# A change to a kernel

A Trainium2 kernel in Tile. Each change is traced through the code before it is run; then its result is given, and at the end why.

## The inputs

From the reference program:

~~~python
D_MODEL = 1024
BATCH = 1
SEQ = 1024
DEPTH = 2
N_META = 16
MIX_WIDTH = D_MODEL
DIFF_WIDTH = MIX_WIDTH // 2
FOX_WIDTH = MIX_WIDTH - DIFF_WIDTH
DIFF_QK_DIM = 64
DIFF_V_DIM = 2 * DIFF_QK_DIM
DIFF_HEADS = DIFF_WIDTH // DIFF_V_DIM
FOX_HEAD_DIM = 64
FOX_HEADS = FOX_WIDTH // FOX_HEAD_DIM
ROPE_THETA = 10000.0
Q_BLOCK = 128
NORM_EPS = 1e-6
SPLITS = (DIFF_HEADS * 2 * DIFF_QK_DIM, DIFF_HEADS * 2 * DIFF_QK_DIM, DIFF_WIDTH, DIFF_WIDTH,
          FOX_WIDTH, FOX_WIDTH, FOX_WIDTH, FOX_WIDTH, FOX_HEADS)
PROJ_WIDTH = sum(SPLITS)
kernel_name = 'hymba_diff_fox_hybrid'
_drawn_inputs = setup_inputs
def setup_inputs(seed: int = 0) -> dict:
    key = jax.random.key(seed)
    ks = jax.random.split(key, 14)
    f32 = jnp.float32
    x = jax.random.normal(ks[0], (BATCH, SEQ, D_MODEL), f32)
    meta_tokens = jax.random.normal(ks[1], (N_META, D_MODEL), f32)
    norm_g = 1.0 + 0.02 * jax.random.normal(ks[2], (DEPTH, D_MODEL), f32)
    w_in = jax.random.normal(ks[3], (DEPTH, D_MODEL, PROJ_WIDTH), f32) * D_MODEL ** -0.5
    b_forget = (jnp.linspace(1.0, 6.0, FOX_HEADS, dtype=f32)[None, :]
                + 0.1 * jax.random.normal(ks[4], (DEPTH, FOX_HEADS), f32))
    lam_q1 = 0.1 * jax.random.normal(ks[5], (DEPTH, DIFF_QK_DIM), f32)
    lam_k1 = 0.1 * jax.random.normal(ks[6], (DEPTH, DIFF_QK_DIM), f32)
    lam_q2 = 0.1 * jax.random.normal(ks[7], (DEPTH, DIFF_QK_DIM), f32)
    lam_k2 = 0.1 * jax.random.normal(ks[8], (DEPTH, DIFF_QK_DIM), f32)
    subln_g = 1.0 + 0.02 * jax.random.normal(ks[9], (DEPTH, DIFF_WIDTH), f32)
    w_out = jax.random.normal(ks[10], (DEPTH, MIX_WIDTH, D_MODEL), f32) * MIX_WIDTH ** -0.5
    final_g = 1.0 + 0.02 * jax.random.normal(ks[11], (D_MODEL,), f32)
    return {'x': x, 'meta_tokens': meta_tokens, 'norm_g': norm_g, 'w_in': w_in,
            'b_forget': b_forget, 'lam_q1': lam_q1, 'lam_k1': lam_k1, 'lam_q2': lam_q2,
            'lam_k2': lam_k2, 'subln_g': subln_g, 'w_out': w_out, 'final_g': final_g}
def setup_inputs(seed=0):
    import zlib
    import numpy as np
    out = dict(_drawn_inputs(seed))
    spreads = {}
    factors = {'norm_g': 2.963, 'subln_g': 6.469, 'final_g': 2.827}
    for name, (base, spread) in spreads.items():
        noise = np.random.default_rng([zlib.crc32(name.encode()), seed]).standard_normal(out[name].shape)
        drawn = base * np.exp(spread * noise) if base else spread * noise
        out[name] = __import__('jax').numpy.asarray(drawn.astype(out[name].dtype))
    for name, factor in factors.items():
        out[name] = (out[name] * factor).astype(out[name].dtype)
    return out
~~~

## The kernel

This version passes the check below.

~~~python
import math
from contextlib import ExitStack
import numpy as np
import concourse.bass as bass
import concourse.tile as tile
from concourse import mybir
from concourse.masks import make_identity
from concourse.mybir import AxisListType as AX
from concourse._compat import with_exitstack
F32 = mybir.dt.float32
F32R = mybir.dt.float32r
BF16 = mybir.dt.bfloat16
I32 = mybir.dt.int32
AF = mybir.ActivationFunctionType
ALU = mybir.AluOpType
P = 128
NM = 16
SEQ = 1024
L = NM + SEQ
D = 1024
KT = D // P
NB = SEQ // P
NEG = -1.0e30
EPS = 1e-6
DEPTH = 2
ST = 3
NE = 5
NES = 2
TLS = False
MW = 456
WRQ = 1
WRB = 3
PSB = (2, 3, 2, 1)
Z_AT = {0: [0], 1: [1], 2: [2], 3: [3], 7: [4, 5, 6, 7]}
def bcast_rows(ap, n):
    return bass.AP(tensor=ap.tensor, offset=ap.offset, ap=[[0, n]] + list(ap.ap))
@with_exitstack
def hybrid_kernel(ctx: ExitStack, tc: tile.TileContext, x, meta, norm_g, w_in, b_forget,
                  lam_q1, lam_k1, lam_q2, lam_k2, subln_g, w_out, final_g, cos_t, sin_t, out):
    nc = tc.nc
    PS = bass.MemoryType.PSUM
    x2 = x[0]
    out2 = out[0]
    const = ctx.enter_context(tc.tile_pool(name="const", bufs=1))
    wp = ctx.enter_context(tc.tile_pool(name="wp", bufs=3))
    vp = ctx.enter_context(tc.tile_pool(name="vp", bufs=2))
    stk = ctx.enter_context(tc.tile_pool(name="stk", bufs=2))
    big = ctx.enter_context(tc.tile_pool(name="big", bufs=4))
    ptp = ctx.enter_context(tc.tile_pool(name="ptp", bufs=2))
    sm = ctx.enter_context(tc.tile_pool(name="sm", bufs=6))
    dr = ctx.enter_context(tc.tile_pool(name="dr", bufs=1, space=bass.MemoryType.DRAM))
    ps_j = ctx.enter_context(tc.tile_pool(name="ps_j", bufs=PSB[0], space=PS))
    ps_s = ctx.enter_context(tc.tile_pool(name="ps_s", bufs=PSB[1], space=PS))
    ps_t = ctx.enter_context(tc.tile_pool(name="ps_t", bufs=PSB[2], space=PS))
    ps_o = ctx.enter_context(tc.tile_pool(name="ps_o", bufs=PSB[3], space=PS))
    def f32(ap):
        return ap.bitcast(F32) if ap.dtype == F32R else ap
    def dma(dst, src):
        nc.sync.dma_start(out=f32(dst), in_=f32(src))
    def pj(nm="pj"):
        return ps_j.tile([P, 512], F32, name=nm, tag="pj")
    def pss():
        return ps_s.tile([P, 512], F32, name="pss")
    def pt():
        return ps_t.tile([P, 512], F32, name="pt")
    def po():
        return ps_o.tile([P, 512], F32, name="po")
    def st(name):
        return big.tile([P, L], F32, name=name, tag="st", bufs=ST)
    def et(name, w=L):
        if w <= NM + 2 * P:
            return big.tile([P, NM + 2 * P], F32, name=name, tag="es", bufs=NES)
        return big.tile([P, L], F32, name=name, tag="e", bufs=NE)
    def q2t(name, dt=F32R):
        return big.tile([P, L], dt, name=name, tag="q2", bufs=2)
    ident = const.tile([P, P], F32, name="ident")
    make_identity(nc, ident)
    mask = const.tile([P, MW], BF16, name="mask")
    nc.gpsimd.memset(mask, 0.0)
    nc.gpsimd.affine_select(out=mask, in_=mask, compare_op=ALU.is_ge, fill=NEG, base=MW - P,
                            pattern=[[-1, MW]], channel_multiplier=1)
    onesr = const.tile([P, P], F32R, name="onesr")
    nc.vector.memset(onesr.bitcast(F32), 1.0)
    ones = onesr.bitcast(F32)
    rawm_d = const.tile([P, 96], F32, name="rawm_d")
    nc.vector.memset(rawm_d, 0.0)
    XTh = const.tile([P, KT, L], F32R, name="XTh")
    XTl = const.tile([P, KT, L], F32R, name="XTl")
    h1 = dr.tile([L, D], F32, name="h1")
    ms = [dr.tile([P, L], F32, name=f"ms{j}") for j in range(8)]
    augq = dr.tile([4, 8, L], F32, name="augq")
    augk = dr.tile([4, 8, L], F32, name="augk")
    fx = dr.tile([8, L], F32, name="fx")
    nlam = const.tile([P, DEPTH], F32, name="nlam")
    gsc = const.tile([P, DEPTH, 4], F32, name="gsc")
    bft = const.tile([8, DEPTH], F32, name="bft")
    lams = const.tile([P, 2, DEPTH], F32, name="lams")
    def setup_scalars():
        dma(bft, b_forget.rearrange("l h -> h l"))
        dma(gsc, subln_g.rearrange("l (h p) -> p l h", p=P))
        lamv = big.tile([P, 4, DEPTH, 64], F32, name="lamv", tag="st", bufs=ST)
        for i, v in enumerate((lam_q1, lam_k1, lam_q2, lam_k2)):
            dma(lamv[:, i], bcast_rows(v, P))
        lamp = big.tile([P, 2, DEPTH, 64], F32, name="lamp", tag="st", bufs=ST)
        nc.vector.tensor_tensor(out=lamp, in0=lamv[:, 0::2], in1=lamv[:, 1::2], op=ALU.mult)
        nc.vector.tensor_reduce(out=lams, in_=lamp, axis=AX.X, op=ALU.add)
        nc.scalar.activation(lams, lams, AF.Exp)
        nc.vector.tensor_tensor(out=nlam, in0=lams[:, 1], in1=lams[:, 0], op=ALU.subtract)
        for l in range(DEPTH):
            li = 0.8 - 0.6 * math.exp(-0.3 * l)
            nc.vector.tensor_scalar(out=nlam[:, l:l + 1], in0=nlam[:, l:l + 1], scalar1=-li, scalar2=None, op0=ALU.add)
            nc.vector.tensor_scalar(out=gsc[:, l], in0=gsc[:, l], scalar1=0.5 * (1.0 - li), scalar2=None, op0=ALU.mult)
        for name, val, dst in (("negrow", -1.0, augq[0:2]), ("onerow", 1.0, augk[2:4])):
            row = big.tile([8, L], F32, name=name, tag="st", bufs=ST)
            nc.gpsimd.memset(row, val)
            for r in range(2):
                dma(dst[r], row)
    def blk(b):
        return (0, NM) if b == 0 else (NM + P * (b - 1), P)
    def rsqrt(dst, v, n, m, tmp):
        iy = dst[:n, :m].bitcast(I32)
        nc.vector.tensor_scalar(out=iy, in0=v[:n, :m].bitcast(I32), scalar1=1, scalar2=None,
                                op0=ALU.logical_shift_right)
        nc.vector.tensor_scalar(out=iy, in0=iy, scalar1=-1.0, scalar2=1597463007.0, op0=ALU.mult, op1=ALU.add)
        for _ in range(3):
            nc.vector.scalar_tensor_tensor(out=tmp[:n, :m], in0=dst[:n, :m], scalar=-0.5, in1=dst[:n, :m],
                                           op0=ALU.mult, op1=ALU.mult)
            nc.vector.tensor_tensor(out=tmp[:n, :m], in0=tmp[:n, :m], in1=v[:n, :m], op=ALU.mult)
            nc.vector.scalar_tensor_tensor(out=dst[:n, :m], in0=tmp[:n, :m], scalar=1.5, in1=dst[:n, :m],
                                           op0=ALU.add, op1=ALU.mult)
    def rms_stats(hbs, junk):
        ss = sm.tile([P, 4, 4], F32, name="ss", tag="ss", bufs=2)
        m = len(hbs)
        rows = max(n for _, n in hbs)
        if any(n < rows for _, n in hbs):
            nc.vector.memset(ss[:, 0], 1.0)
        for c, (hb, n) in enumerate(hbs):
            nc.scalar.activation(junk[c][:n], hb[:n], AF.Square, accum_out=ss[:n, 0, c:c + 1])
        nc.vector.tensor_scalar(out=ss[:rows, 1, :m], in0=ss[:rows, 0, :m], scalar1=1.0 / D, scalar2=EPS,
                                op0=ALU.mult, op1=ALU.add)
        rsqrt(ss[:, 2], ss[:, 1], rows, m, ss[:, 3])
        return [ss[:, 2, c:c + 1] for c in range(m)]
    def rms_apply(hb, n, r, gb, dst, on_pool=False):
        if on_pool:
            nc.scalar.mul(dst[:n], hb[:n], r[:n])
            nc.gpsimd.tensor_tensor(out=dst[:n], in0=dst[:n], in1=gb[:n], op=ALU.mult)
        else:
            nc.vector.scalar_tensor_tensor(out=dst[:n], in0=hb[:n], scalar=r[:n], in1=gb[:n],
                                           op0=ALU.mult, op1=ALU.mult)
    def put_ut(b, u):
        t0, n = blk(b)
        for a in range(2):
            ps = pt()
            psv = ps[:, :4 * n].rearrange("p (k t) -> p k t", k=4)
            for k in range(4):
                nc.tensor.transpose(psv[:, k], u[:n, (4 * a + k) * P:(4 * a + k + 1) * P], ident[:n, :n])
            hv = XTh[:, 4 * a:4 * a + 4, t0:t0 + n]
            nc.scalar.copy(hv, psv)
            nc.vector.tensor_tensor(out=XTl[:, 4 * a:4 * a + 4, t0:t0 + n], in0=psv,
                                    in1=hv.bitcast(F32), op=ALU.subtract)
    def load_w(l, col):
        his, los = [], []
        for hf in range(4 // WRQ):
            raw = wp.tile([P, 2 * WRQ, P], F32, name="wraw", tag="wraw", bufs=WRB)
            kr = 256 * WRQ
            dma(raw, w_in[l, kr * hf:kr * hf + kr, col:col + P].rearrange("(k p) c -> p k c", p=P))
            for qt in range(WRQ):
                r = raw[:, 2 * qt:2 * qt + 2]
                hi = wp.tile([P, 2, P], F32R, name="whi", tag="whi", bufs=6)
                nc.gpsimd.tensor_scalar(out=hi, in0=r, scalar1=1.0, scalar2=1.0, op0=ALU.mult, op1=ALU.mult)
                lo = wp.tile([P, 2, P], F32R, name="wlo", tag="wlo", bufs=6)
                nc.gpsimd.tensor_tensor(out=lo, in0=r, in1=hi.bitcast(F32), op=ALU.subtract)
                his.append(hi)
                los.append(lo)
        return his, los
    CH_ALL = [(0, 348), (348, 346), (694, 346)]
    CH_REAL = [(NM, 342), (NM + 342, 342), (NM + 684, 340)]
    CH_BLK = [(0, NM + 2 * P), (NM + 2 * P, 3 * P), (NM + 5 * P, 3 * P)]
    late = []
    def run_late():
        while late:
            late.pop(0)()
    def proj(l, col, chunks, evac):
        his, los = load_w(l, col)
        for t0, n in chunks:
            ps = pj(f"pj_{l}_{col}")
            cnt = 0
            for k in range(KT):
                hi, lo = his[k // 2][:, k % 2, :], los[k // 2][:, k % 2, :]
                for w, xx in ((hi, XTh), (lo, XTh), (hi, XTl)):
                    nc.tensor.matmul(ps[:, :n], lhsT=w, rhs=xx[:, k, t0:t0 + n],
                                     start=(cnt == 0), stop=(cnt == 23))
                    cnt += 1
            run_late()
            evac(ps, t0, n)
            yield 24 * n / 2370.0
    def forget(l):
        raw = wp.tile([P, KT, 8], F32, name="wf", tag="wraw", bufs=WRB)
        dma(raw, w_in[l, :, 4096:4104].rearrange("(k p) c -> p k c", p=P))
        A, B = [], []
        for qt in range(4):
            a = wp.tile([P, 2, P], F32R, name="wfa", tag="whi", bufs=6)
            b = wp.tile([P, 2, P], F32R, name="wfb", tag="wlo", bufs=6)
            nc.gpsimd.memset(a.bitcast(F32), 0.0)
            nc.gpsimd.memset(b.bitcast(F32), 0.0)
            r = raw[:, 2 * qt:2 * qt + 2]
            nc.vector.tensor_copy(a[:, :, 0:8], r)
            nc.vector.tensor_tensor(out=a[:, :, 32:40], in0=r, in1=a[:, :, 0:8].bitcast(F32), op=ALU.subtract)
            nc.vector.tensor_copy(b[:, :, 32:40], r)
            A.append(a)
            B.append(b)
        for t0, n in CH_ALL:
            ps = pj()
            cnt = 0
            for kk in range(KT):
                for w, xx in ((A, XTh), (B, XTl)):
                    nc.tensor.matmul(ps[:, :n], lhsT=w[kk // 2][:, kk % 2, :], rhs=xx[:, kk, t0:t0 + n],
                                     start=(cnt == 0), stop=(cnt == 15))
                    cnt += 1
            e = big.tile([P, 384], F32, name="fe", tag="ck", bufs=2)
            nc.scalar.copy(e[0:8, :n], ps[32:40, :n])
            nc.vector.scalar_tensor_tensor(out=e[0:8, :n], in0=ps[0:8, :n], scalar=bft[:, l:l + 1],
                                           in1=e[0:8, :n], op0=ALU.add, op1=ALU.add)
            dma(fx[:, t0:t0 + n], e[0:8, :n])
            yield 16 * n / 2370.0
        NS = L // 16
        F = big.tile([P, NM + 2 * P], F32, name="fg", tag="es", bufs=NES)
        X, E, T, G = (F[:, i * NS:(i + 1) * NS] for i in range(4))
        off = F[:, 4 * NS:4 * NS + 1]
        tri = big.tile([P, NM + 2 * P], F32, name="tri", tag="es", bufs=NES)[:, 0:P]
        tri3 = tri.rearrange("p (a b) -> p a b", b=16)
        nc.gpsimd.memset(tri, 1.0)
        for base, pat, cm in ((-1, [[16, 8], [1, 16]], -1), (0, [[-16, 8], [0, 16]], 1), (15, [[16, 8], [0, 16]], -1)):
            nc.gpsimd.affine_select(out=tri3, in_=tri3, compare_op=ALU.is_ge, fill=0.0, base=base,
                                    pattern=pat, channel_multiplier=cm)
        dma(X, fx.rearrange("h (s j) -> (h s) j", j=NS))
        nc.scalar.activation(E, X, AF.Abs)
        nc.scalar.activation(E, E, AF.Exp, scale=-1.0)
        nc.vector.tensor_scalar(out=T, in0=E, scalar1=1.0, scalar2=None, op0=ALU.add)
        nc.scalar.activation(G, T, AF.Ln)
        nc.vector.tensor_scalar(out=T, in0=T, scalar1=-1.0, scalar2=None, op0=ALU.add)
        nc.vector.tensor_tensor(out=E, in0=E, in1=T, op=ALU.subtract)
        nc.scalar.activation(T, G, AF.Exp, scale=-1.0)
        nc.vector.tensor_tensor(out=E, in0=E, in1=T, op=ALU.mult)
        nc.vector.tensor_tensor(out=E, in0=E, in1=G, op=ALU.add)
        nc.vector.scalar_tensor_tensor(out=X, in0=X, scalar=0.0, in1=E, op0=ALU.min, op1=ALU.subtract)
        nc.vector.tensor_tensor_scan(out=G, data0=ones[:, 0:NS], data1=X, initial=0.0, op0=ALU.mult, op1=ALU.add)
        ps = pt()
        nc.tensor.matmul(ps[:, 0:1], lhsT=tri, rhs=G[:, NS - 1:NS], start=True, stop=True)
        nc.vector.tensor_copy(off, ps[:, 0:1])
        nc.vector.tensor_scalar(out=X, in0=G, scalar1=off, scalar2=None, op0=ALU.add)
        ch, cl = E.bitcast(F32R), T.bitcast(F32R)
        nc.vector.tensor_copy(ch, X)
        nc.vector.tensor_tensor(out=cl, in0=X, in1=ch.bitcast(F32), op=ALU.subtract)
        for dst, src in ((augq[2], ch), (augq[3], cl), (augk[0], ch), (augk[1], cl)):
            dma(dst.rearrange("h (s j) -> (h s) j", j=NS), src)
        yield 0.0
    class Unit:
        pass
    def unit_cols(j):
        base = (128 * j) if j < 4 else (2048 + 128 * (j - 4))
        return base, base + 512, base + 1024, base + 1536
    def unit_proj(l, j, U, tabs):
        diff = j < 4
        cq, ck, cv, _ = unit_cols(j)
        tq = 0 if l == 0 else NM
        ch_q = CH_ALL if l == 0 else CH_REAL
        U.diff, U.j, U.l, U.tq = diff, j, l, tq
        lowhalf, tophalf = slice(0, 64), slice(64, 128)
        halves = (lowhalf, tophalf)
        def project(col, chunks, t_lo, scale, split):
            if not diff:
                def ev(ps, t0, n):
                    split(ps, 0, scale, t0, n)
                yield from proj(l, col, chunks, ev)
                return
            raw = st("raw")
            def ev(ps, t0, n):
                nc.scalar.activation(raw[:, t0:t0 + n], ps[:, :n], AF.Copy, scale=scale)
            yield from proj(l, col, chunks, ev)
            sw = st("sw")
            for a, b in ((0, 32), (32, 0), (64, 96), (96, 64)):
                dma(sw[a:a + 32, t_lo:], raw[b:b + 32, t_lo:])
            nc.vector.tensor_tensor(out=raw[:, t_lo:], in0=raw[:, t_lo:], in1=tabs[0][:, t_lo:], op=ALU.mult)
            nc.gpsimd.tensor_tensor(out=sw[:, t_lo:], in0=sw[:, t_lo:], in1=tabs[1][:, t_lo:], op=ALU.mult)
            nc.vector.tensor_tensor(out=raw[:, t_lo:], in0=raw[:, t_lo:], in1=sw[:, t_lo:], op=ALU.add)
            split(raw, t_lo, 1.0, t_lo, L - t_lo)
        def sub(dst, src, scale, hi):
            if scale == 1.0:
                nc.vector.tensor_tensor(out=dst, in0=src, in1=hi.bitcast(F32), op=ALU.subtract)
            else:
                nc.vector.scalar_tensor_tensor(out=dst, in0=src, scalar=scale, in1=hi.bitcast(F32),
                                               op0=ALU.mult, op1=ALU.subtract)
        def hi_part(dst, src, scale):
            if scale == 1.0:
                nc.scalar.copy(dst, src)
            else:
                nc.scalar.activation(dst, src, AF.Copy, scale=scale)
        U.K1 = [stk.tile([P, L], F32R, name=f"k{m}") for m in range(2)]
        def split_k(src, c0, scale, t0, n):
            for m in range(2):
                x = src[halves[m], c0:c0 + n]
                hi = U.K1[m][halves[m], t0:t0 + n]
                hi_part(hi, x, scale)
                sub(U.K1[m][halves[1 - m], t0:t0 + n], x, scale, hi)
        yield from project(ck, CH_ALL, 0, 1.0, split_k)
        U.Qa = [stk.tile([P, L], F32R, name=f"qa{m}") for m in range(2)]
        ql = stk.tile([P, L], F32R, name="ql", tag="ql")
        def split_q(src, c0, scale, t0, n):
            for m in range(2):
                x = src[halves[m], c0:c0 + n]
                hi = U.Qa[m][halves[m], t0:t0 + n]
                hi_part(hi, x, scale)
                sub(ql[halves[m], t0:t0 + n], x, scale, hi)
        yield from project(cq, ch_q, tq, 0.125, split_q)
        for m in range(2):
            dma(U.Qa[m][halves[1 - m], tq:], U.Qa[m][halves[m], tq:])
        if diff:
            U.Qb = [ql[halves[m]] for m in range(2)]
            U.Kb = [U.K1[m][halves[m]] for m in range(2)]
        else:
            U.Qb, U.Kb = [], []
            for m in range(2):
                k2, q2 = q2t("k2"), st("q2").bitcast(F32R)
                dma(k2[0:64], U.K1[m][halves[m]])
                dma(k2[64:68], augk[:, 2 * (j - 4) + m])
                dma(q2[0:64, tq:], ql[halves[m], tq:])
                dma(q2[64:68, tq:], augq[:, 2 * (j - 4) + m, tq:])
                U.Qb.append(q2[0:68])
                U.Kb.append(k2[0:68])
        V = vp.tile([P, NB, 2, P], F32R, name="V")
        V4 = V.rearrange("p b a (c d) -> p b (a c) d", d=64)
        Vm = vp.tile([96, 2, P], F32R, name="Vm")
        def evv(ps, t0, n):
            vr = big.tile([P, 384], F32, name="vr", tag="ck", bufs=2)
            nc.scalar.activation(vr[:, :n], ps[:, :n], AF.Copy, scale=1.0 if diff else 0.5)
            late.append(lambda: transpose_v(vr, t0, n))
        def transpose_v(vr, t0, n):
            tok = t0
            if t0 == 0:
                rm3 = rawm_d.rearrange("p (r c) -> p r c", r=3)
                for r in ((0, 1, 2) if diff else (0, 1)):
                    nc.vector.tensor_copy(rm3[:, r, 0:NM], vr[:, 0:NM])
                ps = pj("vt")
                nc.tensor.transpose(ps[0:96, 0:P], rawm_d, ident)
                if diff:
                    nc.scalar.copy(Vm[:, 0, :], ps[0:96, 0:P])
                    nc.vector.tensor_tensor(out=Vm[32:64, 0, :], in0=ps[32:64, 0:P],
                                            in1=Vm[32:64, 0, :].bitcast(F32), op=ALU.subtract)
                else:
                    Vm4 = Vm.rearrange("p a (c d) -> p (a c) d", d=64)
                    src = ps[0:96, 0:P].rearrange("p (m d) -> p m d", m=2)
                    nc.scalar.copy(Vm4[:, 0::3, :], src)
                    nc.vector.tensor_tensor(out=Vm4[:, 1:3, :], in0=src, in1=Vm4[:, 0::3, :].bitcast(F32),
                                            op=ALU.subtract)
                tok = NM
            b0 = (tok - NM) // P
            nb = (t0 + n - tok) // P
            ps = pj("vt")
            for b in range(nb):
                o = tok + b * P - t0
                nc.tensor.transpose(ps[:, b * P:(b + 1) * P], vr[:, o:o + P], ident)
            if diff:
                hv, lv = V[:, b0:b0 + nb, 0, :], V[:, b0:b0 + nb, 1, :]
                src = ps[:, :nb * P].rearrange("p (b d) -> p b d", d=P)
            else:
                hv, lv = V4[:, b0:b0 + nb, 0::3, :], V4[:, b0:b0 + nb, 1:3, :]
                src = ps[:, :nb * P].rearrange("p (b m d) -> p b m d", m=2, d=64)
            nc.scalar.copy(hv, src)
            nc.vector.tensor_tensor(out=lv, in0=src, in1=hv.bitcast(F32), op=ALU.subtract)
        yield from proj(l, cv, CH_BLK, evv)
        U.V, U.Vm = V, Vm
        if j == 0 or j > 4:
            run_late()
    def unit_gate(l, U, from_dram):
        tq = U.tq
        cz = unit_cols(U.j)[3]
        if from_dram:
            OT = big.tile([P, L], F32, name="otl", tag="ot", bufs=2)
            dma(OT[:, tq:], ms[U.j][:, tq:])
        else:
            OT = U.OT
        def evz(ps, t0, n):
            gt = big.tile([P, 384], F32, name="gt", tag="ck", bufs=2)
            nc.scalar.activation(gt[:, :n], ps[:, :n], AF.Tanh, scale=0.5)
            nc.vector.scalar_tensor_tensor(out=gt[:, :n], in0=gt[:, :n], scalar=1.0,
                                           in1=ps[:, :n], op0=ALU.add, op1=ALU.mult)
            nc.vector.tensor_tensor(out=OT[:, t0:t0 + n], in0=OT[:, t0:t0 + n], in1=gt[:, :n], op=ALU.mult)
        yield from proj(l, cz, CH_ALL if l == 0 else CH_REAL, evz)
        dma(ms[U.j][:, tq:], OT[:, tq:])
    def scores(U, m, i):
        t = NM + P * i
        W = NM + P * (i + 1)
        if W <= 512:
            chs = [(0, W)]
        elif W <= 1024:
            chs = [(0, W // 2), (W // 2, W // 2)]
        else:
            chs = [(0, 348), (348, 346), (694, 346)]
        s = sm.tile([P, 8], F32, name="sst", tag="sst", bufs=8)
        E = et("E", W)
        nch = len(chs)
        pts = []
        for c, (c0, n) in enumerate(chs):
            ps = pss()
            nn = max(n, 256)
            nc.tensor.matmul(ps[:, :nn], lhsT=U.Qa[m][:, t:t + P], rhs=U.K1[m][:, c0:c0 + nn],
                             start=True, stop=False)
            nc.tensor.matmul(ps[:, :nn], lhsT=U.Qb[m][:, t:t + P], rhs=U.Kb[m][:, c0:c0 + nn],
                             start=False, stop=True)
            if c == nch - 1:
                nc.vector.tensor_tensor_reduce(out=E[:, c0:c0 + n], in0=ps[:, :n], in1=mask[:, MW - n:],
                                               scale=1.0, scalar=NEG, op0=ALU.add, op1=ALU.max,
                                               accum_out=s[:, c:c + 1])
                pts.append((E[:, c0:c0 + n], c0, n))
            else:
                nc.vector.tensor_reduce(out=s[:, c:c + 1], in_=ps[:, :n], axis=AX.X, op=ALU.max, negate=True)
                pts.append((ps[:, :n], c0, n))
        if nch == 1:
            nc.vector.tensor_scalar(out=s[:, 3:4], in0=s[:, 0:1], scalar1=-1.0, scalar2=None, op0=ALU.mult)
        else:
            if nch == 3:
                nc.vector.tensor_tensor(out=s[:, 0:1], in0=s[:, 0:1], in1=s[:, 1:2], op=ALU.min)
            nc.vector.scalar_tensor_tensor(out=s[:, 3:4], in0=s[:, nch - 1:nch], scalar=-1.0, in1=s[:, 0:1],
                                           op0=ALU.mult, op1=ALU.min)
        for c, (src, c0, n) in enumerate(pts):
            nc.scalar.activation(E[:, c0:c0 + n], src, AF.Exp, bias=s[:, 3:4], accum_out=s[:, 4 + c:5 + c])
        if nch > 1:
            nc.vector.tensor_reduce(out=s[:, 4:5], in_=s[:, 4:4 + nch], axis=AX.X, op=ALU.add)
        nc.vector.reciprocal(out=s[:, 7:8], in_=s[:, 4:5])
        return E, s[:, 7:8], W
    def probs(U, hd, i):
        if U.diff:
            E1, r1, W = scores(U, 0, i)
            E2, r2, _ = scores(U, 1, i)
            nc.vector.tensor_tensor(out=r2, in0=r2, in1=nlam[:, U.l:U.l + 1], op=ALU.mult)
            nc.gpsimd.tensor_scalar(out=E2[:, :W], in0=E2[:, :W], scalar1=r2, scalar2=1.0, op0=ALU.mult, op1=ALU.mult)
            nc.vector.scalar_tensor_tensor(out=E1[:, :W], in0=E1[:, :W], scalar=r1, in1=E2[:, :W],
                                           op0=ALU.mult, op1=ALU.add)
            return E1
        E, r, W = scores(U, hd, i)
        nc.gpsimd.tensor_scalar(out=E[:, :W], in0=E[:, :W], scalar1=r, scalar2=1.0, op0=ALU.mult, op1=ALU.mult)
        return E
    def finish_o(U, hd, ps, t0, n):
        OT = U.OT
        if U.diff:
            nc.scalar.copy(OT[:, t0:t0 + n], ps[:, :n])
            sq = ptp.tile([P, 256], F32, name="sq", tag="pm")
            nc.scalar.activation(sq[:, :n], ps[:, :n], AF.Square)
            pq = pt()
            nb = (n + P - 1) // P
            for b in range(nb):
                w = min(n, P)
                nc.tensor.matmul(pq[0:w, b:b + 1], lhsT=sq[:, P * b:P * b + w], rhs=ones[:, 0:1], start=True, stop=True)
            c0 = 0 if n < P else 1 + (t0 - NM) // P
            nc.vector.tensor_scalar(out=U.vr[0:w, 0, c0:c0 + nb], in0=pq[0:w, 0:nb], scalar1=1.0 / P, scalar2=EPS,
                                    op0=ALU.mult, op1=ALU.add)
        else:
            a = 64 * hd
            b = 64 - a
            tmp = ptp.tile([P, 256], F32, name="otmp", tag="pm")
            nc.scalar.copy(tmp[a:a + 64, :n], ps[b:b + 64, :n])
            nc.vector.tensor_tensor(out=OT[a:a + 64, t0:t0 + n], in0=ps[a:a + 64, :n], in1=tmp[a:a + 64, :n],
                                    op=ALU.add)
    def split_pt(ps, hi, lo):
        nc.scalar.copy(hi, ps)
        nc.vector.tensor_tensor(out=lo, in0=ps, in1=hi.bitcast(F32), op=ALU.subtract)
    def pv_meta(U, hd, o, pm, n, first, last):
        kk = 96 if U.diff else 64
        nc.tensor.matmul(o[:, :n], lhsT=U.Vm[0:kk, hd, :], rhs=pm[0:kk, :n], start=first, stop=last)
    def split_meta(U, ps, n):
        pm = ptp.tile([96, 256], F32R, name="pm")
        nc.scalar.copy(pm[0:32, :n], ps[0:32, :n])
        b = 32
        if U.diff:
            nc.scalar.copy(pm[32:64, :n], ps[0:32, :n])
            b = 64
        nc.vector.tensor_tensor(out=pm[b:b + 32, :n], in0=ps[0:32, :n], in1=pm[0:32, :n].bitcast(F32),
                                op=ALU.subtract)
        return pm
    def pv(U, hd, o, kb, hi, lo, last):
        if U.diff:
            nc.tensor.matmul(o[:, :256], lhsT=U.V[:, kb, 0, :], rhs=hi, start=False, stop=False)
            nc.tensor.matmul(o[:, :256], lhsT=U.V[:, kb, 1, :], rhs=hi, start=False, stop=False)
            nc.tensor.matmul(o[:, :256], lhsT=U.V[:, kb, 0, :], rhs=lo, start=False, stop=last)
        else:
            nc.tensor.matmul(o[:, :256], lhsT=U.V[:, kb, hd, :], rhs=hi, start=False, stop=False)
            nc.tensor.matmul(o[:, :256], lhsT=U.V[:, kb, hd, :], rhs=lo, start=False, stop=last)
    def attend_meta(U):
        s = sm.tile([P, 8], F32, name="sst", tag="sst", bufs=8)
        pm2 = sm.tile([16, 2, 32], F32, name="pm2", tag="pm2", bufs=1)
        nc.vector.memset(pm2, 0.0)
        for m in range(2):
            ps = pss()
            nc.tensor.matmul(ps[:, 0:NM], lhsT=U.Qa[m][:, 0:P], rhs=U.K1[m][:, 0:NM], start=True, stop=False)
            nc.tensor.matmul(ps[:, 0:NM], lhsT=U.Qb[m][:, 0:P], rhs=U.Kb[m][:, 0:NM], start=False, stop=True)
            e = pm2[:, m, 0:16]
            nc.vector.tensor_tensor(out=e, in0=ps[0:16, 0:NM], in1=mask[0:16, MW - P:MW - P + NM], op=ALU.add)
            nc.vector.tensor_reduce(out=s[0:16, m:m + 1], in_=e, axis=AX.X, op=ALU.max, negate=True)
            nc.scalar.activation(e, e, AF.Exp, bias=s[0:16, m:m + 1], accum_out=s[0:16, 2 + m:3 + m])
        nc.vector.reciprocal(out=s[0:16, 4:6], in_=s[0:16, 2:4])
        if U.diff:
            nc.vector.tensor_tensor(out=s[0:16, 5:6], in0=s[0:16, 5:6], in1=nlam[0:16, U.l:U.l + 1], op=ALU.mult)
        for m in range(2):
            nc.vector.tensor_scalar(out=pm2[:, m, 0:16], in0=pm2[:, m, 0:16], scalar1=s[0:16, 4 + m:5 + m],
                                    scalar2=None, op0=ALU.mult)
        if U.diff:
            nc.vector.tensor_tensor(out=pm2[:, 0, 0:16], in0=pm2[:, 0, 0:16], in1=pm2[:, 1, 0:16], op=ALU.add)
        for hd in range(1 if U.diff else 2):
            ps = pt()
            nc.tensor.transpose(ps[0:32, 0:16], pm2[:, hd], ident[0:16, 0:16])
            pm = split_meta(U, ps, 16)
            o = po()
            pv_meta(U, hd, o, pm, 16, True, True)
            finish_o(U, hd, o, 0, 16)
    def attend(U):
        U.OT = big.tile([P, L], F32, name="OT", tag="ot", bufs=2)
        if U.diff:
            U.vr = sm.tile([P, 3, 12], F32, name="vr_", tag="subn", bufs=2)
            if U.l == 0:
                nc.gpsimd.memset(U.vr, 1.0)
        if U.l == 0:
            attend_meta(U)
            yield 1.0
        nh = 1 if U.diff else 2
        for hd in range(nh):
            for c in range(4):
                P0 = probs(U, hd, 2 * c)
                yield (1 + U.diff) * (NM + P * (2 * c + 1)) * 2 / 2370.0
                P1 = probs(U, hd, 2 * c + 1)
                yield (1 + U.diff) * (NM + P * (2 * c + 2)) * 2 / 2370.0
                o = po()
                ps = pt()
                nc.tensor.transpose(ps[0:32, 0:P], P0[:, 0:32], ident)
                nc.tensor.transpose(ps[0:32, P:2 * P], P1[:, 0:32], ident)
                pm = split_meta(U, ps, 256)
                pv_meta(U, hd, o, pm, 256, True, False)
                for g in range(c):
                    ps = pt()
                    for a in range(2):
                        k0 = NM + (2 * g + a) * P
                        for b, PP in enumerate((P0, P1)):
                            nc.tensor.transpose(ps[:, (2 * a + b) * P:(2 * a + b + 1) * P], PP[:, k0:k0 + P], ident)
                    hi = ptp.tile([P, 512], F32R, name="pth", bufs=3)
                    lo = ptp.tile([P, 512], F32R, name="ptl", bufs=2)
                    split_pt(ps, hi, lo)
                    for a in range(2):
                        sl = slice(256 * a, 256 * a + 256)
                        pv(U, hd, o, 2 * g + a, hi[:, sl], lo[:, sl], False)
                    yield 1.2
                ps = pt()
                k0 = NM + 2 * c * P
                nc.tensor.transpose(ps[:, 0:P], P0[:, k0:k0 + P], ident)
                nc.tensor.transpose(ps[:, P:2 * P], P1[:, k0:k0 + P], ident)
                nc.tensor.transpose(ps[:, 2 * P:3 * P], P1[:, k0 + P:k0 + 2 * P], ident)
                hi = ptp.tile([P, 512], F32R, name="pth", bufs=3)
                lo = ptp.tile([P, 512], F32R, name="ptl", bufs=2)
                nc.gpsimd.memset(hi[:, 0:P].bitcast(F32), 0.0)
                nc.gpsimd.memset(lo[:, 0:P].bitcast(F32), 0.0)
                split_pt(ps[:, 0:3 * P], hi[:, P:4 * P], lo[:, P:4 * P])
                pv(U, hd, o, 2 * c, hi[:, P:3 * P], lo[:, P:3 * P], False)
                hv = hi.rearrange("p (a t) -> p a t", t=P)[:, 0::3, :]
                lv = lo.rearrange("p (a t) -> p a t", t=P)[:, 0::3, :]
                pv(U, hd, o, 2 * c + 1, hv, lv, True)
                finish_o(U, hd, o, NM + 256 * c, 256)
                yield 1.2
    def sub_norm(U):
        tq = U.tq
        OT = U.OT
        if U.l == 0:
            rsqrt(U.vr[:, 1], U.vr[:, 0], NM, 1, U.vr[:, 2])
        rsqrt(U.vr[:, 1, 1:9], U.vr[:, 0, 1:9], P, 8, U.vr[:, 2, 1:9])
        yh, yl = U.vr[:, 2].bitcast(F32R), U.vr[:, 0]
        c0 = 0 if U.l == 0 else 1
        nc.vector.tensor_copy(yh[:, c0:9], U.vr[:, 1, c0:9])
        nc.vector.tensor_tensor(out=yl[:, c0:9], in0=U.vr[:, 1, c0:9], in1=yh[:, c0:9].bitcast(F32), op=ALU.subtract)
        pieces = ([(0, NM, [0])] if U.l == 0 else []) + [(NM + 512 * h, 512, range(1 + 4 * h, 5 + 4 * h)) for h in range(2)]
        for t0, n, cols in pieces:
            dh = ptp.tile([P, 512], F32R, name="pth", bufs=3)
            dl = ptp.tile([P, 512], F32R, name="ptl", bufs=2)
            w = min(n, P)
            for y, dg in ((yh.bitcast(F32), dh), (yl, dl)):
                for i, c in enumerate(cols):
                    nc.vector.tensor_scalar(out=dg[:, i * P:i * P + w], in0=ident[:, 0:w], scalar1=y[:, c:c + 1],
                                            scalar2=None, op0=ALU.mult)
            ps = pt()
            nc.tensor.matmul(ps[:, :n], lhsT=onesr, rhs=dh[:, :n], start=True, stop=False)
            nc.tensor.matmul(ps[:, :n], lhsT=onesr, rhs=dl[:, :n], start=False, stop=True)
            nc.vector.scalar_tensor_tensor(out=OT[:, t0:t0 + n], in0=OT[:, t0:t0 + n],
                                           scalar=gsc[:, U.l, U.j:U.j + 1],
                                           in1=ps[:, :n], op0=ALU.mult, op1=ALU.mult)
    def drain(g):
        for _ in g:
            pass
    def weave(ga, gb, ta, tb):
        a = b = 0.0
        da = db = False
        while not (da and db):
            if not da and (db or a / ta <= b / tb):
                try:
                    a += next(ga)
                except StopIteration:
                    da = True
            else:
                try:
                    b += next(gb)
                except StopIteration:
                    db = True
    hbs = []
    gb = None
    for b in range(NB + 1):
        t0, n = blk(b)
        hb = (et if b % 2 else st)("hb")[:, :D]
        dma(hb[:n], meta if b == 0 else x2[P * (b - 1):P * b])
        hbs.append((hb, n))
        if b == 1:
            gb = big.tile([P, L], F32, name="gb", tag="ot", bufs=2)[:, :D]
            dma(gb, bcast_rows(norm_g[0], P))
    for grp in ((0, 1), (2, 3), (4, 5), (6, 7, 8)):
        us = [stk.tile([P, L], F32, name="u", tag=("k0", "k1", "qa0", "qa1")[b % 4])[:, :D] for b in grp]
        rs = rms_stats([hbs[b] for b in grp], us)
        for b, u, r in zip(grp, us, rs):
            rms_apply(*hbs[b], r, gb, u, on_pool=b in (3, 5, 7))
            put_ut(b, u)
    setup_scalars()
    for l in range(DEPTH):
        tabs = (q2t("cos", F32), q2t("sin", F32))
        dma(tabs[0], cos_t)
        dma(tabs[1], sin_t)
        units = [Unit() for _ in range(8)]
        tq = 0 if l == 0 else NM
        drain(unit_proj(l, 0, units[0], tabs))
        for j in range(8):
            drain(attend(units[j]))
            here = Z_AT.get(j, [])
            if j < 7:
                if j >= 4 and j not in here:
                    dma(ms[j][:, tq:], units[j].OT[:, tq:])
                drain(unit_proj(l, j + 1, units[j + 1], tabs))
            if j == 0:
                drain(forget(l))
            if j < 4:
                sub_norm(units[j])
                if j not in here:
                    dma(ms[j][:, tq:], units[j].OT[:, tq:])
            for jj in here:
                drain(unit_gate(l, units[jj], jj != j))
        run_late()
        tq = 0 if l == 0 else NM
        slots = [(t, stk) for _ in range(2) for t in ("k0", "k1", "qa0", "qa1", "ql")] + [("ot", big)] * 2 + [("e", big)] * 4
        nb_ = {"e": NE}
        wo = []
        for k in range(KT):
            pair = []
            for i in range(2):
                tg, pl = slots[2 * k + i]
                pair.append(pl.tile([P, L], F32R, name=f"wo_{tg}", tag=tg, bufs=nb_.get(tg, 2)))
            for hf in range(4 // WRQ):
                c = slice(256 * WRQ * hf, 256 * WRQ * hf + 256 * WRQ)
                raw = wp.tile([P, 256 * WRQ], F32, name="wor", tag="wraw", bufs=WRB)
                dma(raw, w_out[l, P * k:P * k + P, c])
                nc.scalar.copy(pair[0][:, c], raw)
                (nc.gpsimd if k % 2 else nc.vector).tensor_tensor(out=pair[1][:, c], in0=raw,
                                                                  in1=pair[0][:, c].bitcast(F32), op=ALU.subtract)
            wo.append(pair)
        for j in range(8):
            if j < 7:
                mt = st("mt")
                dma(mt[:, tq:], ms[j][:, tq:])
            else:
                mt = units[7].OT
            nc.scalar.copy(XTh[:, j, tq:], mt[:, tq:])
            nc.vector.tensor_tensor(out=XTl[:, j, tq:], in0=mt[:, tq:], in1=XTh[:, j, tq:].bitcast(F32),
                                    op=ALU.subtract)
        gb = et("gb")[:, :D]
        dma(gb, bcast_rows(norm_g[l + 1] if l + 1 < DEPTH else final_g, P))
        def out_mm(ps, b, hf, k):
            m0 = blk(b)[0]
            for i, (w, xx) in enumerate(((0, XTh), (1, XTh), (0, XTl))):
                nc.tensor.matmul(ps, lhsT=xx[:, k, m0:m0 + P], rhs=wo[k][w][:, 512 * hf:512 * hf + 512],
                                 start=(k == 0 and i == 0), stop=(k == KT - 1 and i == 2))
        def out_tail(b, pss_):
            t0, n = blk(b)
            hb = st("hb")[:, :D]
            if l == 0:
                dma(hb[:n], meta if b == 0 else x2[P * (b - 1):P * b])
            else:
                dma(hb[:n], h1[t0:t0 + n])
            for hf in range(2):
                c = slice(512 * hf, 512 * hf + 512)
                nc.vector.tensor_tensor(out=hb[:n, c], in0=pss_[hf][:n], in1=hb[:n, c], op=ALU.add)
            if l == 0 and b > 0:
                dma(h1[t0:t0 + n], hb[:n])
            u = st("u")[:, :D]
            r, = rms_stats([(hb, n)], [u])
            rms_apply(hb, n, r, gb, u)
            if l == 0:
                return lambda: put_ut(b, u)
            dma(out2[P * (b - 1):P * b], u)
            return lambda: None
        blocks = list(range(NB + 1)) if l == 0 else list(range(1, NB + 1))
        first, rest = blocks[:3], blocks[3:]
        acc = {}
        for b, mk in zip(first, ((pj, pj), (pss, pss), (pss, po))):
            acc[b] = [mk[0](), mk[1]()]
        for k in range(KT):
            for b in first:
                for hf in range(2):
                    out_mm(acc[b][hf], b, hf, k)
        todo = [out_tail(b, acc[b]) for b in first]
        for b in rest:
            ps2 = [pj(), pss()]
            for hf in range(2):
                for k in range(KT):
                    out_mm(ps2[hf], b, hf, k)
            for f in todo:
                f()
            todo = [out_tail(b, ps2)]
        for f in todo:
            f()
_INS = ['x', 'meta_tokens', 'norm_g', 'w_in', 'b_forget', 'lam_q1', 'lam_k1', 'lam_q2', 'lam_k2',
        'subln_g', 'w_out', 'final_g']
_OUTS = [((1, SEQ, D), 'float32')]
def rope_tables():
    half = 32
    inv = (np.float32(10000.0) ** (-np.arange(half, dtype=np.float32) / np.float32(half))).astype(np.float32)
    ang = (np.arange(L, dtype=np.float32)[:, None] * inv[None, :]).astype(np.float32).astype(np.float64)
    cos = np.cos(ang).astype(np.float32).T
    sin = np.sin(ang).astype(np.float32).T
    return (np.ascontiguousarray(np.concatenate([cos, cos, cos, cos])),
            np.ascontiguousarray(np.concatenate([-sin, sin, -sin, sin])))
def kernel(**inputs):
    import concourse.bacc as _bacc
    from concourse.bass_utils import run_bass_kernel_spmd as _run
    nc = _bacc.Bacc("TRN2", target_bir_lowering=False, num_devices=1)
    arrays, args = {}, []
    named = [(n, np.ascontiguousarray(inputs[n])) for n in _INS]
    cos, sin = rope_tables()
    named += [("rope_cos", cos), ("rope_sin", sin)]
    for name, a in named:
        arrays[f"in_{name}_dram"] = a
        args.append(nc.dram_tensor(f"in_{name}_dram", a.shape, mybir.dt.from_np(a.dtype), kind="ExternalInput").ap())
    for i, (shape, dtype) in enumerate(_OUTS):
        dt = mybir.dt.from_np(np.dtype(dtype))
        args.append(nc.dram_tensor(f"out_{i}_dram", shape, dt, kind="ExternalOutput").ap())
    with tile.TileContext(nc, schedule_with_timeline_sim=TLS) as tc:
        hybrid_kernel(tc, *args)
    r = _run(nc, [arrays], core_ids=[0])
    return r.results[0]["out_0_dram"]
~~~

## The check

Each version is built for the chip and then run in the instruction-level simulator with its race detector on. The run must end, and the outputs must be finite and agree with the reference within bounds. A version can fail by a data race, a semaphore race, a deadlock, NaN or inf, wrong values, a read of memory that it has not written, or a refusal by the build. The simulator fills memory that was never written with NaN and refuses most reads of bytes that still belong to an earlier tile. Tile gives a tile its slot at its first write; tiles of one tag take their slots in the order in which the code first writes them, while other ready work may be reordered; a deadlock over slots is found when the kernel is built. The race detector takes semaphore waits and drains, with what follows from them, as order. Queue order serves between TensorE's matmuls and transposes, except in the row-tile case below; on another engine it does not order a compute instruction's write after an earlier compute instruction's read, whatever the distance. It also counts as data races, when nothing orders them, two engines on one PSUM bank and 32-partition quadrant, reads included; two matmuls from different row tiles of one tiling mode into one bank and quadrant; and two Pool instructions in which different Q7 cores both read or both write the same 16 partitions, the cores being counted from each operand's start partition. A wait on an engine's compute instruction covers its earlier compute instructions. Most reads of SBUF or PSUM bytes last written under another tensor's name are refused, padding included.

## Change 1, to the kernel above

~~~diff
--- before.py
+++ after.py
@@ -26,11 +26,12 @@
 ST = 3
 NE = 5
 NES = 2
-TLS = False
+TLS = True
 MW = 456
+AHEAD = 2
 WRQ = 1
 WRB = 3
-PSB = (2, 3, 2, 1)
+PSB = (2, 2, 3, 1)
 Z_AT = {0: [0], 1: [1], 2: [2], 3: [3], 7: [4, 5, 6, 7]}
 def bcast_rows(ap, n):
     return bass.AP(tensor=ap.tensor, offset=ap.offset, ap=[[0, n]] + list(ap.ap))
@@ -391,16 +392,11 @@
     def scores(U, m, i):
         t = NM + P * i
         W = NM + P * (i + 1)
-        if W <= 512:
-            chs = [(0, W)]
-        elif W <= 1024:
-            chs = [(0, W // 2), (W // 2, W // 2)]
-        else:
-            chs = [(0, 348), (348, 346), (694, 346)]
+        nch = 1 if W <= 400 else 2 if W <= 784 else 3
+        n0 = min(W // nch, MW - P)
+        chs = [(c * n0, n0 if c < nch - 1 else W - c * n0) for c in range(nch)]
         s = sm.tile([P, 8], F32, name="sst", tag="sst", bufs=8)
         E = et("E", W)
-        nch = len(chs)
-        pts = []
         for c, (c0, n) in enumerate(chs):
             ps = pss()
             nn = max(n, 256)
@@ -408,25 +404,11 @@
                              start=True, stop=False)
             nc.tensor.matmul(ps[:, :nn], lhsT=U.Qb[m][:, t:t + P], rhs=U.Kb[m][:, c0:c0 + nn],
                              start=False, stop=True)
-            if c == nch - 1:
-                nc.vector.tensor_tensor_reduce(out=E[:, c0:c0 + n], in0=ps[:, :n], in1=mask[:, MW - n:],
-                                               scale=1.0, scalar=NEG, op0=ALU.add, op1=ALU.max,
-                                               accum_out=s[:, c:c + 1])
-                pts.append((E[:, c0:c0 + n], c0, n))
-            else:
-                nc.vector.tensor_reduce(out=s[:, c:c + 1], in_=ps[:, :n], axis=AX.X, op=ALU.max, negate=True)
-                pts.append((ps[:, :n], c0, n))
-        if nch == 1:
-            nc.vector.tensor_scalar(out=s[:, 3:4], in0=s[:, 0:1], scalar1=-1.0, scalar2=None, op0=ALU.mult)
-        else:
-            if nch == 3:
-                nc.vector.tensor_tensor(out=s[:, 0:1], in0=s[:, 0:1], in1=s[:, 1:2], op=ALU.min)
-            nc.vector.scalar_tensor_tensor(out=s[:, 3:4], in0=s[:, nch - 1:nch], scalar=-1.0, in1=s[:, 0:1],
-                                           op0=ALU.mult, op1=ALU.min)
-        for c, (src, c0, n) in enumerate(pts):
-            nc.scalar.activation(E[:, c0:c0 + n], src, AF.Exp, bias=s[:, 3:4], accum_out=s[:, 4 + c:5 + c])
-        if nch > 1:
-            nc.vector.tensor_reduce(out=s[:, 4:5], in_=s[:, 4:4 + nch], axis=AX.X, op=ALU.add)
+            k = mask[:, MW - n:] if c == nch - 1 else mask[:, 0:n]
+            nc.vector.tensor_tensor_reduce(out=E[:, c0:c0 + n], in0=ps[:, :n], in1=k, scale=1.0, scalar=NEG,
+                                           op0=ALU.add, op1=ALU.max, accum_out=s[:, c:c + 1])
+        nc.vector.tensor_reduce(out=s[:, 3:4], in_=s[:, 0:nch], axis=AX.X, op=ALU.max, negate=True)
+        nc.scalar.activation(E[:, :W], E[:, :W], AF.Exp, bias=s[:, 3:4], accum_out=s[:, 4:5])
         nc.vector.reciprocal(out=s[:, 7:8], in_=s[:, 4:5])
         return E, s[:, 7:8], W
     def probs(U, hd, i):
@@ -530,12 +512,13 @@
                 P1 = probs(U, hd, 2 * c + 1)
                 yield (1 + U.diff) * (NM + P * (2 * c + 2)) * 2 / 2370.0
                 o = po()
-                ps = pt()
-                nc.tensor.transpose(ps[0:32, 0:P], P0[:, 0:32], ident)
-                nc.tensor.transpose(ps[0:32, P:2 * P], P1[:, 0:32], ident)
-                pm = split_meta(U, ps, 256)
-                pv_meta(U, hd, o, pm, 256, True, False)
-                for g in range(c):
+                def meta_keys():
+                    ps = pt()
+                    nc.tensor.transpose(ps[0:32, 0:P], P0[:, 0:32], ident)
+                    nc.tensor.transpose(ps[0:32, P:2 * P], P1[:, 0:32], ident)
+                    pm = split_meta(U, ps, 256)
+                    return lambda: pv_meta(U, hd, o, pm, 256, True, False)
+                def full(g):
                     ps = pt()
                     for a in range(2):
                         k0 = NM + (2 * g + a) * P
@@ -544,24 +527,36 @@
                     hi = ptp.tile([P, 512], F32R, name="pth", bufs=3)
                     lo = ptp.tile([P, 512], F32R, name="ptl", bufs=2)
                     split_pt(ps, hi, lo)
-                    for a in range(2):
-                        sl = slice(256 * a, 256 * a + 256)
-                        pv(U, hd, o, 2 * g + a, hi[:, sl], lo[:, sl], False)
+                    def use():
+                        for a in range(2):
+                            sl = slice(256 * a, 256 * a + 256)
+                            pv(U, hd, o, 2 * g + a, hi[:, sl], lo[:, sl], False)
+                    return use
+                def diagonal():
+                    ps = pt()
+                    k0 = NM + 2 * c * P
+                    nc.tensor.transpose(ps[:, 0:P], P0[:, k0:k0 + P], ident)
+                    nc.tensor.transpose(ps[:, P:2 * P], P1[:, k0:k0 + P], ident)
+                    nc.tensor.transpose(ps[:, 2 * P:3 * P], P1[:, k0 + P:k0 + 2 * P], ident)
+                    hi = ptp.tile([P, 512], F32R, name="pth", bufs=3)
+                    lo = ptp.tile([P, 512], F32R, name="ptl", bufs=2)
+                    nc.gpsimd.memset(hi[:, 0:P].bitcast(F32), 0.0)
+                    nc.gpsimd.memset(lo[:, 0:P].bitcast(F32), 0.0)
+                    split_pt(ps[:, 0:3 * P], hi[:, P:4 * P], lo[:, P:4 * P])
+                    def use():
+                        pv(U, hd, o, 2 * c, hi[:, P:3 * P], lo[:, P:3 * P], False)
+                        hv = hi.rearrange("p (a t) -> p a t", t=P)[:, 0::3, :]
+                        lv = lo.rearrange("p (a t) -> p a t", t=P)[:, 0::3, :]
+                        pv(U, hd, o, 2 * c + 1, hv, lv, True)
+                    return use
+                todo = []
+                for step in [meta_keys] + [lambda g=g: full(g) for g in range(c)] + [diagonal]:
+                    todo.append(step())
+                    if len(todo) > AHEAD:
+                        todo.pop(0)()
                     yield 1.2
-                ps = pt()
-                k0 = NM + 2 * c * P
-                nc.tensor.transpose(ps[:, 0:P], P0[:, k0:k0 + P], ident)
-                nc.tensor.transpose(ps[:, P:2 * P], P1[:, k0:k0 + P], ident)
-                nc.tensor.transpose(ps[:, 2 * P:3 * P], P1[:, k0 + P:k0 + 2 * P], ident)
-                hi = ptp.tile([P, 512], F32R, name="pth", bufs=3)
-                lo = ptp.tile([P, 512], F32R, name="ptl", bufs=2)
-                nc.gpsimd.memset(hi[:, 0:P].bitcast(F32), 0.0)
-                nc.gpsimd.memset(lo[:, 0:P].bitcast(F32), 0.0)
-                split_pt(ps[:, 0:3 * P], hi[:, P:4 * P], lo[:, P:4 * P])
-                pv(U, hd, o, 2 * c, hi[:, P:3 * P], lo[:, P:3 * P], False)
-                hv = hi.rearrange("p (a t) -> p a t", t=P)[:, 0::3, :]
-                lv = lo.rearrange("p (a t) -> p a t", t=P)[:, 0::3, :]
-                pv(U, hd, o, 2 * c + 1, hv, lv, True)
+                for f in todo:
+                    f()
                 finish_o(U, hd, o, NM + 256 * c, 256)
                 yield 1.2
     def sub_norm(U):
@@ -701,7 +696,7 @@
         blocks = list(range(NB + 1)) if l == 0 else list(range(1, NB + 1))
         first, rest = blocks[:3], blocks[3:]
         acc = {}
-        for b, mk in zip(first, ((pj, pj), (pss, pss), (pss, po))):
+        for b, mk in zip(first, ((pj, pj), (pss, pss), (pt, pt))):
             acc[b] = [mk[0](), mk[1]()]
         for k in range(KT):
             for b in first:
~~~

### Trace

1. The hunks in order.
- Constants: `TLS` becomes True, `AHEAD = 2` is new, and `PSB` goes from (2, 3, 2, 1) to (2, 2, 3, 1). So `ps_s` has 2 banks and `ps_t` has 3.
- `scores`, chunks: new `nch`, `n0`, `chs`; `pts` is gone.
- `scores`, body: every chunk goes through `tensor_tensor_reduce` into `E` with a mask slice. One `tensor_reduce` writes `s[:, 3:4]`, and one in-place Exp runs over `E[:, :W]`.
- `attend`: the meta, full and diagonal steps become closures. Their `pv` matmuls are delayed through `todo`; tags `pm`, `pth`, `ptl` and pool `ps_t` are touched.
- Output stage: block 3 of `first` takes `(pt, pt)` instead of `(pss, po)`.

2. Banks. 2+2+3+1 = 8 tiles of 512 fp32, which is 2 KiB each. The Trainium skill's PSUM page gives 8 banks of 2 KiB per partition, so the pools fill PSUM exactly.

3. Chunks by hand, with MW - P = 328.
- W=144, 272, 400: nch 1. `n0` is not used for the last chunk, so n = W.
- W=528: (0,264),(264,264). W=656: (0,328),(328,328). W=784: n0 = min(392,328), giving (0,328),(328,456).
- W=912: three of 304. W=1040: n0 = min(346,328), giving (0,328),(328,328),(656,384).
Every W is covered without gap. Largest n is 456, under 512 and equal to MW. `nn` exceeds n only at W=144, where K1[:, 0:256] lies inside the 1040 written columns. The last reach is 656+384 = 1040. No access leaves its tile.

4. Does the mask slice of a non-last chunk hide valid keys? The `affine_select` keeps 0 where 328 + p - j >= 0. `mask[:, 0:n]` has j up to 327 at most, so it is zero even for p=0. For the last chunk, column k is kept when k <= n - 128 + p, so key c0+k <= NM + P*i + p, the causal limit. At W=784, n=456, the slice starts at 0 and the same formula gives k <= 328+p. The cap on `n0` is what makes the first case exact.

5. Maxima. `accum_out` of each chunk is a maximum starting at NEG, all of one sign now. `tensor_reduce(... in_=s[:, 0:nch], op=ALU.max, negate=True)` gives minus the row maximum, which the Exp takes as bias. Columns 0..nch-1 are written before it. Masked entries are about -1e30, and their exponentials are 0. The Exp's `accum_out` is `s[:, 4:5]`, which `reciprocal` reads; columns 5 and 6 are read by nobody. The in-place Exp has identical input and output patterns. The operands are one PSUM tensor and one SBUF tensor, so VectorE's limit of one PSUM tensor input is kept.

6. Can `ps_s` with 2 slots stall? Each `ps` is now released after its own `tensor_tensor_reduce`. Three chunks rotate over two slots, and no later read holds one. Previously the Exp held all three chunks.

7. Order of the accumulation in `o`. c=0: meta, diagonal; length 2 is not above 2, so both run in the final loop, meta first. c=1: meta, full0, diagonal pops meta; then full0, diagonal. c=3: meta, f0, f1 pops meta, f2 pops f0, diagonal pops f1, then f2, diagonal. `start=True` is only on `pv_meta` and `stop=True` only on the diagonal's last matmul, always first and last. No other group uses that bank meanwhile, so no `first_mm` clears its bits.

8. Late binding. `full` gets g through `lambda g=g`. `hi`, `lo` and `pm` are locals of each call. `o`, `c`, `P0`, `P1` are read from the generator, and `todo` is emptied before c advances. The closures see the right objects.

9. Suspicion: does `ptl` with bufs=2 deadlock? At c=3, step f2 first writes lo2 while lo0 and lo1 are both unread, since f0's `use` is coded after f2. So lo2 waits for the release of lo0, which needs f0's `pv` matmuls. Those need hi0, lo0, V and the earlier matmul `pv_meta` on `o`; none needs lo2. f0's matmuls are ready work and may go ahead of the blocked subtract. f2's transposes hold one of three `ps_t` slots, and f0's matmuls need no `ps_t` slot. The diagonal at c=3 waits in the same way on lo1, through f1's matmuls; at c=2 it waits on lo0. `pth` with 3 slots has room: hi1, hi2 and the diagonal's. There is no cycle, only a wait that consumes some of the lookahead.

10. Does `o` or `pm` close such a cycle? `o` (1 slot) waits for the previous `finish_o`, whose `pq` comes before the next meta `ps` in `ps_t` order, and its `sq` comes between pm_c and pm_{c+1} in tag `pm` with 2 slots. pm_c is freed by `pv_meta`, which waits on nothing later. Closed by the `for f in todo: f()` ahead of `finish_o`.

11. Tag `es`, 2 slots, at a differential unit's c=0: P0 holds one, E1 of i=1 the other, and E2 of i=1 needs P0's release. P0's transposes are in `meta_keys` and `diagonal`, writing two `ps_t` tiles that then wait for P1. Two of the three slots are held and P0's reads can finish without P1, so E2 gets its slot. Earlier `ps_t` tiles are all releasable, as in step 9.

12. Output stage. Blocks 1 to 3 take two `pj`, two `pss`, two `pt`. In layer 0, u of the third block needs one of three `st` slots, with u0, u1 and hb2 live. u0 is freed by `put_ut(0)`, coded later, which needs a `ps_t` tile. The accumulators hold two of three, so one is free, and `out_tail`'s additions free those two without needing u2. With `ps_t` at 2 slots those additions would have to come first; here even that is not required. The rest blocks' `pj`/`pss` follow after the additions. Matmul outputs cover all 128 rows before the reads.

13. `TLS = True` selects another scheduling order; its inner lines are not printed. The data dependencies and slot waits above hold for any order that respects them, and no step relies on timing.

14. Weighing. No new operand is illegal, the numerics are the same function with a plainer maximum, and the mask slices are exact. The riskiest access is the first write of the third `lo` in tag `ptl`, resolved by `pv` of f0 depending only on hi0, lo0, V and `o`. The residual risk is the unseen scheduler mode. The forecast is that this version passes.

Verdict before the run: it passes the check (chance of passing: 84 in 100).

### Result

The version passed the check.

## Why change 1 passed

A near version deadlocked:

~~~text
DeadlockException: Deadlock detected!
Tile vr__2939 (needed by I-2940, InstMemset from kernel.py::522) is waiting for a slot of tag 'subn' of pool 'sm' (bufs=2); all of that tag's slots are held by vr__1904, vr__748.
Tile pm2_2942 (needed by I-2943, InstMemset from kernel.py::493) is waiting for a slot of tag 'pm2' (without tag= or offset=, a tile's tag is its name) of pool 'sm' (bufs=1); all of that tag's slots are held by pm2_1907.
Tile E_815 (needed by I-819, InstCustomDveAnt from kernel.py::413) is waiting for a slot of tag 'es' of pool 'big' (bufs=2); all of that tag's slots are held by E_785, E_806.
[cut]
~~~

From that version to this one (the hunks that bear on the fault; 2 others are left out):

~~~diff
--- before.py
+++ after.py
@@ -27,10 +27,10 @@
 NE = 5
 NES = 2
-TLS = False
+TLS = True
 MW = 456
-AHEAD = 1
+AHEAD = 2
 WRQ = 1
 WRB = 3
-PSB = (2, 4, 1, 1)
+PSB = (2, 2, 3, 1)
 Z_AT = {0: [0], 1: [1], 2: [2], 3: [3], 7: [4, 5, 6, 7]}
 def bcast_rows(ap, n):
~~~

The easiest break is at `c = 0` of a differential unit. `E` tiles with W = 144 and W = 272 share tag `es`, with `NES = 2`. P0 holds one slot and the E1 of the next block the other. That block's E2 needs P0 released, so both of P0's transposes must run: one in `meta_keys`, one in `diagonal`. Each step writes its own `ps_t` tile, and each tile also takes P1 transposes (one in `meta_keys`, two in `diagonal`) before it can be evacuated. P1 needs E2. So two `ps_t` slots must be available while P1 is missing.

`PSB = (2, 2, 3, 1)` gives three. The near version's `PSB = (2, 4, 1, 1)` gave one. The `meta_keys` tile held it waiting for P1, the `diagonal` tile could not start, P0 stayed live, and E2 had no slot. The message shows this end: `E_815` waits on `es`, held by `E_785` and `E_806`, likely E2, P0 and E1. The `vr_` and `pm2` waits are likely knock-on waits of later units; the rest is cut.

`AHEAD` delays only the `pv` uses, and both widths give a single chunk in either `scores`, so neither bears on this cycle. The kernel before the change had two `ps_t` slots, just enough. The rule comes from slot allocation as the message reports it, with the counts from the code.

On a chip. No chip run of this version is shown, and a pass in the simulator leaves that open.

The trace in hindsight. The forecast was right. Step 11 decided it: it names the `es` wait, the two `ps_t` tiles that wait for P1, and the three slots. Step 6 has a false aside: "Previously the Exp held all three chunks". The old last chunk was appended as `E[:, c0:c0 + n]`, so with three chunks the Exp read only two from PSUM. Its conclusion about the new code stands. Step 13 rested on unprinted scheduler lines behind `TLS = True`. The pass settles that doubt for this build, together with the `ptl` wait of step 9 and the `st` wait of step 12.

To carry over. When banks move between PSUM pools, count how many tiles of each pool must be part-written at once before an operand tile can be released. Include tiles that also wait for a second operand whose own slot depends on that release.
